# The cross-engine start of the RWKV chunk loop on TensorE, and the wait-holder helpers in the GpSimd S5 loop and the TensorE chunk loop

A Trainium2 kernel in raw Bass, reviewed for correctness before it was run.

## The reference

~~~python
import math
import jax
import jax.numpy as jnp
from jax import lax
import numpy as np
D_MODEL = 1024
BATCH = 1
SEQ = 512
DEPTH = 2
N_META = 16
RMS_EPS = 1e-6
GN_EPS = 64e-5
RWKV_HEADS = 12
RWKV_HEAD_DIM = 64
RWKV_DIM = RWKV_HEADS * RWKV_HEAD_DIM
DECAY_LORA = 64
AAA_LORA = 64
GATE_LORA = 128
RWKV_COLS = 3 * RWKV_DIM + DECAY_LORA + AAA_LORA + GATE_LORA
S5_DIM = D_MODEL - RWKV_DIM
S5_GROUP = 16
S5_GROUPS = S5_DIM // S5_GROUP
S5_STATE = 64
EVEN_IN = RWKV_COLS + S5_DIM
FOX_HEADS = 16
FOX_HEAD_DIM = D_MODEL // FOX_HEADS
ODD_IN = 3 * D_MODEL + FOX_HEADS
Q_BLOCK = 128
D_FF = 2816
CONV_WIDTH = 3
N_EVEN = (DEPTH + 1) // 2
N_ODD = DEPTH // 2
kernel_name = 'hybrid_rwkv7_s5_fox_convffn'
def rms_norm(x, gain):
    xf = x.astype(jnp.float32)
    y = xf * lax.rsqrt(jnp.mean(xf * xf, axis=-1, keepdims=True) + RMS_EPS)
    return (y * gain.astype(jnp.float32)).astype(x.dtype)
def token_shift(p, mu):
    prev = jnp.pad(p, ((0, 0), (1, 0), (0, 0)))[:, :-1]
    return p + (prev - p) * mu
def rwkv7_step(state, inp):
    r_t, w_t, k_t, v_t, kk_t, ka_t = inp
    sa = jnp.einsum('bhvk,bhk->bhv', state, -kk_t)
    state = (state * w_t[:, :, None, :] + sa[..., None] * ka_t[:, :, None, :]
             + v_t[..., None] * k_t[:, :, None, :])
    return state, jnp.einsum('bhvk,bhk->bhv', state, r_t)
def rwkv7_mix(p, mu, w0, w2, a0, a2, g2, k_k, k_a, r_k, ln_w, ln_b):
    bsz, length, _ = p.shape
    hd = (bsz, length, RWKV_HEADS, RWKV_HEAD_DIM)
    p = token_shift(p.astype(jnp.float32), mu)
    splits = [RWKV_DIM, 2 * RWKV_DIM, 3 * RWKV_DIM, 3 * RWKV_DIM + DECAY_LORA,
              3 * RWKV_DIM + DECAY_LORA + AAA_LORA]
    r, k, v, wd, ad, gd = jnp.split(p, splits, axis=-1)
    w = -jax.nn.softplus(-(w0 + jnp.tanh(wd) @ w2)) - 0.5
    decay = jnp.exp(-jnp.exp(w))
    a = jax.nn.sigmoid(a0 + ad @ a2)
    g = jax.nn.sigmoid(gd) @ g2
    kk = (k * k_k).reshape(hd)
    kk = kk / jnp.maximum(jnp.sqrt(jnp.sum(kk * kk, axis=-1, keepdims=True)), 1e-12)
    k = k * (1.0 + (a - 1.0) * k_a)
    r, k, v, decay, a = [t.reshape(hd) for t in (r, k, v, decay, a)]
    xs = tuple(jnp.moveaxis(t, 1, 0) for t in (r, decay, k, v, kk, kk * a))
    state0 = jnp.zeros((bsz, RWKV_HEADS, RWKV_HEAD_DIM, RWKV_HEAD_DIM), jnp.float32)
    _, y = lax.scan(rwkv7_step, state0, xs)
    y = jnp.moveaxis(y, 0, 1)
    mean = jnp.mean(y, axis=-1, keepdims=True)
    var = jnp.mean((y - mean) ** 2, axis=-1, keepdims=True)
    y = ((y - mean) * lax.rsqrt(var + GN_EPS) * ln_w.reshape(RWKV_HEADS, RWKV_HEAD_DIM)
         + ln_b.reshape(RWKV_HEADS, RWKV_HEAD_DIM))
    bonus = jnp.sum(r * k * r_k, axis=-1, keepdims=True) * v
    return (y + bonus).reshape(bsz, length, RWKV_DIM) * g
def complex_linear_combine(e1, e2):
    ar1, ai1, br1, bi1 = e1
    ar2, ai2, br2, bi2 = e2
    return (ar2 * ar1 - ai2 * ai1,
            ar2 * ai1 + ai2 * ar1,
            ar2 * br1 - ai2 * bi1 + br2,
            ar2 * bi1 + ai2 * br1 + bi2)
def s5_mix(u, a_re, a_im, log_dt, b_re, b_im, c_re, c_im, d_skip, glu_w, glu_b):
    bsz, length, _ = u.shape
    f32 = jnp.float32
    uf = u.astype(f32)
    ug = uf.reshape(bsz, length, S5_GROUPS, S5_GROUP)
    a_re = a_re.astype(f32)
    a_im = a_im.astype(f32)
    dt = jnp.exp(log_dt.astype(f32))[:, None]
    mag = jnp.exp(a_re * dt)
    lam_re = mag * jnp.cos(a_im * dt)
    lam_im = mag * jnp.sin(a_im * dt)
    den = a_re * a_re + a_im * a_im
    z_re = ((lam_re - 1.0) * a_re + lam_im * a_im) / den
    z_im = (lam_im * a_re - (lam_re - 1.0) * a_im) / den
    bb_re = z_re[..., None] * b_re - z_im[..., None] * b_im
    bb_im = z_re[..., None] * b_im + z_im[..., None] * b_re
    bu_re = jnp.einsum('gnc,blgc->blgn', bb_re, ug)
    bu_im = jnp.einsum('gnc,blgc->blgn', bb_im, ug)
    shape_a = (1, length, S5_GROUPS, S5_STATE)
    elems = (jnp.broadcast_to(lam_re, shape_a), jnp.broadcast_to(lam_im, shape_a), bu_re, bu_im)
    _, _, h_re, h_im = lax.associative_scan(complex_linear_combine, elems, axis=1)
    y = (jnp.einsum('gcn,blgn->blgc', c_re, h_re)
         - jnp.einsum('gcn,blgn->blgc', c_im, h_im)).reshape(bsz, length, S5_DIM)
    y = jax.nn.gelu(y + d_skip * uf)
    return y * jax.nn.sigmoid(y @ glu_w + glu_b)
def fox_mix(p, b_f, q_gain, k_gain):
    bsz, length, _ = p.shape
    hd = (bsz, length, FOX_HEADS, FOX_HEAD_DIM)
    q, k, v, f_pre = jnp.split(p.astype(jnp.float32), [D_MODEL, 2 * D_MODEL, 3 * D_MODEL], axis=-1)
    q = rms_norm(q.reshape(hd), q_gain)
    k = rms_norm(k.reshape(hd), k_gain)
    v = v.reshape(hd)
    log_f = jax.nn.log_sigmoid(f_pre + b_f)
    cum = jnp.transpose(jnp.cumsum(log_f, axis=1), (0, 2, 1))
    q, k, v = [jnp.transpose(t, (0, 2, 1, 3)) for t in (q, k, v)]
    scale = FOX_HEAD_DIM ** -0.5
    n_blocks = (length - N_META) // Q_BLOCK
    bounds = [(0, N_META)] + [(N_META + i * Q_BLOCK, N_META + (i + 1) * Q_BLOCK)
                              for i in range(n_blocks)]
    outs = []
    for s0, s1 in bounds:
        logits = (jnp.einsum('bhqd,bhkd->bhqk', q[:, :, s0:s1], k[:, :, :s1]) * scale
                  + cum[:, :, s0:s1, None] - cum[:, :, None, :s1])
        causal = jnp.arange(s1)[None, :] <= jnp.arange(s0, s1)[:, None]
        probs = jax.nn.softmax(jnp.where(causal, logits, -jnp.inf), axis=-1)
        outs.append(jnp.einsum('bhqk,bhkd->bhqd', probs, v[:, :, :s1]))
    o = jnp.concatenate(outs, axis=2)
    return jnp.transpose(o, (0, 2, 1, 3)).reshape(bsz, length, D_MODEL)
def conv_gated_mlp(x, w_up, conv_w, conv_b, w_down):
    h = x @ w_up
    h = lax.conv_general_dilated(h, conv_w[:, None, :].astype(h.dtype), (1,),
                                 [(CONV_WIDTH - 1, 0)],
                                 dimension_numbers=('NWC', 'WIO', 'NWC'),
                                 feature_group_count=2 * D_FF) + conv_b
    gate, val = jnp.split(h, 2, axis=-1)
    return (jax.nn.silu(gate) * val) @ w_down
def setup_inputs(seed: int = 0) -> dict:
    key = jax.random.key(seed)
    ks = iter(jax.random.split(key, 40))
    f32 = jnp.float32
    def nrm(shape, scale):
        return scale * jax.random.normal(next(ks), shape, f32)
    n_lin = jnp.arange(RWKV_DIM, dtype=f32) / (RWKV_DIM - 1)
    w0_base = -6.5 + 5.0 * n_lin ** 0.85
    a_im_base = jnp.pi * jnp.arange(S5_STATE, dtype=f32)
    return {
        'x': nrm((BATCH, SEQ, D_MODEL), 1.0),
        'meta_tokens': nrm((N_META, D_MODEL), 1.0),
        'mix_norm': 1.0 + nrm((DEPTH, D_MODEL), 0.02),
        'ffn_norm': 1.0 + nrm((DEPTH, D_MODEL), 0.02),
        'even_w_in': nrm((N_EVEN, D_MODEL, EVEN_IN), D_MODEL ** -0.5),
        'even_w_out': nrm((N_EVEN, D_MODEL, D_MODEL), D_MODEL ** -0.5),
        'rwkv_mu': jax.random.uniform(next(ks), (N_EVEN, RWKV_COLS), f32),
        'rwkv_w0': w0_base[None] + nrm((N_EVEN, RWKV_DIM), 0.1),
        'rwkv_w2': nrm((N_EVEN, DECAY_LORA, RWKV_DIM), 0.1 * DECAY_LORA ** -0.5),
        'rwkv_a0': nrm((N_EVEN, RWKV_DIM), 0.1),
        'rwkv_a2': nrm((N_EVEN, AAA_LORA, RWKV_DIM), AAA_LORA ** -0.5),
        'rwkv_g2': nrm((N_EVEN, GATE_LORA, RWKV_DIM), GATE_LORA ** -0.5),
        'rwkv_k_k': 0.85 + nrm((N_EVEN, RWKV_DIM), 0.02),
        'rwkv_k_a': 1.0 + nrm((N_EVEN, RWKV_DIM), 0.02),
        'rwkv_r_k': nrm((N_EVEN, RWKV_HEADS, RWKV_HEAD_DIM), 0.1),
        'rwkv_ln_w': 1.0 + nrm((N_EVEN, RWKV_DIM), 0.02),
        'rwkv_ln_b': nrm((N_EVEN, RWKV_DIM), 0.02),
        's5_a_re': -0.5 + nrm((N_EVEN, S5_GROUPS, S5_STATE), 0.01),
        's5_a_im': a_im_base[None, None] + nrm((N_EVEN, S5_GROUPS, S5_STATE), 0.01),
        's5_log_dt': jax.random.uniform(next(ks), (N_EVEN, S5_GROUPS), f32,
                                        minval=math.log(1e-3), maxval=math.log(1e-1)),
        's5_b_re': nrm((N_EVEN, S5_GROUPS, S5_STATE, S5_GROUP), (2 * S5_GROUP) ** -0.5),
        's5_b_im': nrm((N_EVEN, S5_GROUPS, S5_STATE, S5_GROUP), (2 * S5_GROUP) ** -0.5),
        's5_c_re': nrm((N_EVEN, S5_GROUPS, S5_GROUP, S5_STATE), S5_STATE ** -0.5),
        's5_c_im': nrm((N_EVEN, S5_GROUPS, S5_GROUP, S5_STATE), S5_STATE ** -0.5),
        's5_d': nrm((N_EVEN, S5_DIM), 1.0),
        's5_glu_w': nrm((N_EVEN, S5_DIM, S5_DIM), S5_DIM ** -0.5),
        's5_glu_b': nrm((N_EVEN, S5_DIM), 0.02),
        'odd_w_in': nrm((N_ODD, D_MODEL, ODD_IN), D_MODEL ** -0.5),
        'odd_w_out': nrm((N_ODD, D_MODEL, D_MODEL), D_MODEL ** -0.5),
        'fox_b_f': jnp.linspace(1.0, 6.0, FOX_HEADS, dtype=f32)[None] + nrm((N_ODD, FOX_HEADS), 0.1),
        'fox_q_gain': 1.0 + nrm((N_ODD, FOX_HEAD_DIM), 0.02),
        'fox_k_gain': 1.0 + nrm((N_ODD, FOX_HEAD_DIM), 0.02),
        'ffn_w_up': nrm((DEPTH, D_MODEL, 2 * D_FF), D_MODEL ** -0.5),
        'ffn_conv_w': nrm((DEPTH, CONV_WIDTH, 2 * D_FF), CONV_WIDTH ** -0.5),
        'ffn_conv_b': nrm((DEPTH, 2 * D_FF), 0.02),
        'ffn_w_down': nrm((DEPTH, D_FF, D_MODEL), D_FF ** -0.5),
    }
def reference(x, meta_tokens, mix_norm, ffn_norm, even_w_in, even_w_out, rwkv_mu, rwkv_w0,
              rwkv_w2, rwkv_a0, rwkv_a2, rwkv_g2, rwkv_k_k, rwkv_k_a, rwkv_r_k, rwkv_ln_w,
              rwkv_ln_b, s5_a_re, s5_a_im, s5_log_dt, s5_b_re, s5_b_im, s5_c_re, s5_c_im, s5_d,
              s5_glu_w, s5_glu_b, odd_w_in, odd_w_out, fox_b_f, fox_q_gain, fox_k_gain,
              ffn_w_up, ffn_conv_w, ffn_conv_b, ffn_w_down):
    bsz = x.shape[0]
    meta = jnp.broadcast_to(meta_tokens[None].astype(x.dtype), (bsz, N_META, D_MODEL))
    h = jnp.concatenate([meta, x], axis=1)
    for layer in range(DEPTH):
        i = layer // 2
        hn = rms_norm(h, mix_norm[layer])
        if layer % 2 == 0:
            p = hn @ even_w_in[i]
            a_out = rwkv7_mix(p[..., :RWKV_COLS], rwkv_mu[i], rwkv_w0[i], rwkv_w2[i],
                              rwkv_a0[i], rwkv_a2[i], rwkv_g2[i], rwkv_k_k[i], rwkv_k_a[i],
                              rwkv_r_k[i], rwkv_ln_w[i], rwkv_ln_b[i])
            b_out = s5_mix(p[..., RWKV_COLS:], s5_a_re[i], s5_a_im[i], s5_log_dt[i],
                           s5_b_re[i], s5_b_im[i], s5_c_re[i], s5_c_im[i], s5_d[i],
                           s5_glu_w[i], s5_glu_b[i])
            mix = jnp.concatenate([a_out, b_out], axis=-1) @ even_w_out[i]
        else:
            p = hn @ odd_w_in[i]
            mix = fox_mix(p, fox_b_f[i], fox_q_gain[i], fox_k_gain[i]) @ odd_w_out[i]
        h = h + mix.astype(h.dtype)
        ffn = conv_gated_mlp(rms_norm(h, ffn_norm[layer]), ffn_w_up[layer], ffn_conv_w[layer],
                             ffn_conv_b[layer], ffn_w_down[layer])
        h = h + ffn.astype(h.dtype)
    return h[:, N_META:]
_drawn_inputs = setup_inputs
def setup_inputs(seed=0):
    import zlib
    import numpy as np
    out = dict(_drawn_inputs(seed))
    spreads = {}
    factors = {'ffn_norm': 2.989,
     'rwkv_w2': 8.0,
     'rwkv_a0': 2.915,
     'rwkv_k_k': 6.699,
     'rwkv_k_a': 4.829,
     'rwkv_ln_w': 5.679,
     'rwkv_ln_b': 5.338,
     's5_a_re': 64.0,
     's5_a_im': 25.928,
     's5_log_dt': 26.88,
     's5_b_re': 36.472,
     's5_b_im': 36.264,
     's5_c_re': 37.632,
     's5_c_im': 35.472,
     's5_glu_b': 34.697,
     'fox_q_gain': 8.0,
     'fox_k_gain': 23.94,
     'ffn_conv_b': 2.911}
    for name, (base, spread) in spreads.items():
        noise = np.random.default_rng([zlib.crc32(name.encode()), seed]).standard_normal(out[name].shape)
        drawn = base * np.exp(spread * noise) if base else spread * noise
        out[name] = jnp.asarray(drawn.astype(out[name].dtype))
    for name, factor in factors.items():
        out[name] = (out[name] * factor).astype(out[name].dtype)
    return out
~~~

## The kernel before

This version failed with a data race:

~~~text
RaceCondition: Single-core race (core 0)
READ(KR_95) without proper synchronization with prior op WRITE(KR_95) which is Pool instruction #67, but this READ is only synchronized with Pool instructions through #65.
Prior Instruction I-588 :  PL TensorCopy wait:S[po_order]>=41 out=[dt.float32@KR_95_set+128:[[1152, 64], [1, 64]]] in=[dt.float32@IDENT_51_set:[[128, 64], [1, 64]]]  update:S[chunk_init]++1
Current Instruction I-1599 :  PE Matmult out=[dt.float32@BK_set:[[4096, 64], [1, 192]]] in=[dt.float32@KR_95_set:[[1152, 64], [1, 192]], dt.float32@BH_96_set:[[384, 64], [1, 64]]] start_tensor_calc=True stop_tensor_calc=True tile_size=(64, 64) tile_position=(0, 0) 
~~~

Parts that the change does not touch are left out, as marked.

~~~python
from contextlib import ExitStack
import math
import concourse.bass as bass
from concourse import mybir
F32 = mybir.dt.float32
F32R = mybir.dt.float32r
ALU = mybir.AluOpType
ACT = mybir.ActivationFunctionType
AXX = mybir.AxisListType.X
ds = bass.ds
P = 128
D_MODEL = 1024
KD = D_MODEL // P
SEQ = 512
N_META = 16
T = SEQ + N_META
HT = T // 2
D_FF = 2816
KF = D_FF // P
RWKV_DIM = 768
PAIRS = RWKV_DIM // P
LORA = 64
S5_TILES = 2
N_STATE_TILES = 8
C = 64
CHUNKS = -(-T // C)
TP = CHUNKS * C
G3 = 3
FOX_PAIRS = 8
QT = 88
NQ = T // QT
RMS_EPS = 1e-6
GN_EPS = 64e-5
DECAY = math.exp(-0.5)
LN_SHIFT = 2.0 ** 30
MASKED = -(2.0 ** 100)
PC_MIX, PC_FFN, PC_MU, PC_W0, PC_A0, PC_KK, PC_KA, PC_RK, PC_LNW, PC_LNB, PC_SD, PC_GLB, PC_ARE, PC_AIM = (
    0, 16, 32, 52, 58, 64, 70, 76, 82, 88, 94, 96, 98, 106)
PC_CONV = 114
CONV_COLS = 4 * 2 * KF
N_PRM = PC_CONV + 2 * CONV_COLS
N_PRM_LOADS = 24
MIXED = (6, 7, 0, 1, 2, 3, 4, 5)
GEMMS = [("in0", 22, KD, 22), ("out0", 8, KD, 8), ("up0", 2 * KF, KD, 2 * KF), ("down0", 16, KF // 2, 8),
# ... lines 45 to 56 left out
def decoder_trunk(nc, a, out, stages=("mix0", "ffn0", "fox", "ffn1")):
    at = plan(stages)
    ctx = ExitStack()
    with ctx:
        base = [16512]
        END = 229368
# ... lines 63 to 82 left out
        H = keep("H", KD, T)
        PRM = keep("PRM", N_PRM)
        IDENT = keep("IDENT", P)
        BONES = keep("BONES", P)
        BONES64 = keep("BONES64", P)
        ONES = keep("ONES", P)
        EPS = keep("EPS", 4)
        GAINS = keep("GAINS", 2)
        MAG = keep("MAG", N_STATE_TILES)
        POW = keep("POW", N_STATE_TILES, 10, 2)
        PCH = keep("PCH", PAIRS, CHUNKS)
        RAW = keep("RAW", 2, KF // 2, P)
        wpos = keep.pos[0]
        WHI = keep("WHI", 2, KF // 2, P, dt=F32R)
        WLO = keep("WLO", 2, KF // 2, P, dt=F32R)
        wend = keep.pos[0]
        hpos = keep.pos[0]
        XNH = keep("XNH", KD, T, dt=F32R)
        XNL = keep("XNL", KD, T, dt=F32R)
        zpos = keep.pos[0]
        z = row(zpos)
        XIN = z("XIN", 5, D_MODEL)
        PRAW = z("PRAW", 6, P)
        SQ = z("SQ", 2, T)
        RST = z("RST", 2, HT)
        NT = z("NT", 2, T)
        z = row(zpos)
        GH = z("GH", KF, T, dt=F32R)
        GL = z("GL", KF, T, dt=F32R)
        CP = z("CP", 2, T + 2)
        CA = z("CA", 2, T)
        SG = z("SG", T)
        GT = z("GT", T)
        z = row(zpos)
        RKV = z("RKV", 20, TP)
        KK = z("KK", PAIRS, TP)
        AA = z("AA", PAIRS, TP)
        SIG = z("SIG", PAIRS, TP)
        r6 = z.pos[0]
        CS = z("CS", PAIRS, TP)
        PP = z("PP", PAIRS, CHUNKS, C + 1)
        UIN = z("UIN", S5_TILES, T)
        tail = z.pos[0]
        PB = put("PB", [P, 2, T + 1], F32, r6)
        DT = put("DT", [P, 2, T], F32, r6 + 2 * (T + 1) * 4 + 24)
        z = row(r6 + 9216)
        WB = z("WB", 2, N_STATE_TILES, P)
        BR = z("BR", 2, N_STATE_TILES, 16)
        BB = z("BB", 2, N_STATE_TILES, 16)
        S5V = z("S5V", 16, N_STATE_TILES)
        assert z.pos[0] <= tail - 4 * S5_TILES * T
        BBM = put("BBM", [P, 2, N_STATE_TILES, P], F32, zpos + 36864)
        U = put("U", [P, 2, N_STATE_TILES, T], F32, hpos)
        W2A2 = put("W2A2", [P, RWKV_DIM], F32, wpos)
        RESET = put("RESET", [P, TP], F32, wpos + 4 * RWKV_DIM)
        G2 = put("G2", [P, RWKV_DIM], F32, wpos)
        GLW = put("GLW", [P, 2, 2 * P], F32, wpos + 4 * RWKV_DIM)
        z = row(wpos)
        KR = z("KR", PAIRS, 3, C)
        BH = z("BH", PAIRS, C)
        KH = z("KH", PAIRS, C)
        VH = z("VH", PAIRS, C)
        MQA = z("MQA", PAIRS, 2, 2, C)
        SS0 = z("SS0", PAIRS, C)
        LVL = z("LVL", 5, P)
# ... lines 148 to 150 left out
        MQ = z("MQ", 2, C)
        assert z.pos[0] <= wend
        z = row(r6)
        AT = z("AT", PAIRS, 2, C)
        XX = z("XX", PAIRS, 2, C)
        XT = z("XT", PAIRS, 2, C)
        TM = z("TM", PAIRS, 2, C)
        BKT = z("BKT", PAIRS, 2, C)
        VT = z("VT", PAIRS, C)
        NG = z("NG", PAIRS, C)
        SA = z("SA", PAIRS, C)
        assert z.pos[0] <= tail - 4 * S5_TILES * T - 8 * T
        FC = put("FC", [P, 2, T], F32, tail - 4 * S5_TILES * T - 8 * T)
# ... lines 164 to 166 left out
        MK = put("MK", [P, 4, P], F32, zpos + 20 * 4 * TP)
        BOTH = put("BOTH", [P, P], F32, wpos + 4 * RWKV_DIM + 4 * TP)
        z = row(r6)
        RS6 = z("RS6", PAIRS, T)
        WC = z("WC", 2, N_STATE_TILES, P)
        CRAW = z("CRAW", 2, 2, 2, C)
# ... lines 173 to 176 left out
        QKV = z("QKV", 24, T)
        FRS = z("FRS", 16, T)
        PTT = z("PTT", 2, NQ, T)
        SS = z("SS", 2, T)
        PR = z("PR", 2, T)
        MX = z("MX", 2)
        SM = z("SM", 2)
        RC = z("RC", 2)
        CM = z("CM", QT)
        CUM = put("CUM", [P, 3, T], F32, zpos + 24 * T * 4 + 16 * T * 4)
        WF = put("WF", [P, KD, 16], F32, zpos + 24 * T * 4 + 16 * T * 4 + 3 * T * 4)
        BF = put("BF", [P, 1], F32, zpos + 24 * T * 4 + 16 * T * 4 + 3 * T * 4 + 512)
        FSQ = put("FSQ", [P, 2, T], F32, zpos + 24 * T * 4 + 16 * T * 4 + 3 * T * 4 + 1024)
        z = row(wpos)
        QS = z("QS", T)
        KS = z("KS", T)
        VF = z("VF", T)
        VS = z("VS", NQ, P)
        CB = z("CB", 2, T)
        RQ = z("RQ", 2, T)
        assert z.pos[0] <= wend
        OT = put("OT", [P, T], F32, zpos + 24 * T * 4)
        OUTB = put("OUTB", [P, 4, D_MODEL], F32, zpos)
        BK = ctx.enter_context(nc.psum_tensor("BK", [P, 8, 512], F32))
        cum_dram = nc.dram_tensor("cum_dram", [16, T], F32, kind="Internal").ap()
        sems = {}
        def S(name):
            if name not in sems:
                sems[name] = ctx.enter_context(nc.semaphore(name))
# ... lines 206 to 321 left out
            if "fox" in stages:
                loads("in1")
                at_least(sp, "ps_free", at["in1"][1] + 24)
                sp.dma_start(WF[:, :, :], a["odd_w_in"][0].rearrange("(k p) n -> p k n", p=P)[:, :, 3 * D_MODEL:]).then_inc(S("wf_in"), 16)
                sp.dma_start(BF[0:16, :], a["fox_b_f"][0].rearrange("(h o) -> h o", o=1)).then_inc(S("wf_in"), 16)
                for s in range(2):
                    load("out1", 0, s)
                at_least(sp, "cum", 1)
                sp.dma_start(cum_dram, CUM[0:16, 0, :]).then_inc(S("cum_out"), 16)
                at_least(sp, "cum_out", 16)
                def bias_rows(i):
                    at_least(sp, "fx_ss", 12 * i)
                    for e in range(2):
                        sp.dma_start(CB[:, e, :], cum_dram[ds(2 * i + e, 1), :].to_broadcast([P, T])).then_inc(S("cb_in"), 16)
                with sp.Fori(0, FOX_PAIRS) as i:
                    bias_rows(i)
                with sp.Fori(1, 4) as i:
                    for s in range(2):
                        load("out1", i, s)
            if "ffn1" in stages:
                loads("up1")
                loads("down1")
            for j in range(4):
                at_least(sp, "o_cp", 2 * j + 2)
                sp.dma_start(out[0, P * j:P * j + P, :], OUTB[:, j, :]).then_inc(S("stored"), 16)
            at_least(sp, "stored", 64)
        @block.gpsimd
        def _(po):
            od = Order(po, "po_order")
            def step(ins):
                od.done(ins)
                od.settle()
            step(po.memset(IDENT[:, :], 0.0))
            po.affine_select(out=IDENT[:, :], in_=IDENT[:, :], compare_op=ALU.not_equal, fill=1.0, base=0,
                             pattern=[[-1, P]], channel_multiplier=1).then_inc(S("ident"), 1)
            at_least(po, "ident", 1)
            for t, v in ((BONES, 1.0), (BONES64, 1.0 / 64)):
                step(po.memset(t[:, :], 0.0))
                step(po.memset(t[0:64, 0:64], v))
                step(po.memset(t[64:128, 64:128], v))
            for i, v in enumerate((RMS_EPS, GN_EPS, 0.5 * math.log(LN_SHIFT))):
                step(po.memset(EPS[:, i:i + 1], v))
            def channel_masks(mk, name):
                step(po.memset(mk[:, :, :], 0.0))
                for e in range(2):
                    for jj in range(4):
                        po.memset(mk[64 * e:64 * e + 64, jj, 16 * (2 * jj + e):16 * (2 * jj + e) + 16], 1.0)\
                            .then_inc(S(name), 1)
                        at_least(po, name, 4 * e + jj + 1)
            channel_masks(MK, "mk")
            po.memset(ONES[:, :], 1.0).then_inc(S("consts"), 1)
            at_least(po, "consts", 1)
            if "mix0" in stages:
                at_least(po, "w_used", 22)
                step(po.memset(MU2[:, :], 1.0))
                step(po.affine_select(out=MU2[:, :], in_=MU2[:, :], compare_op=ALU.is_gt, fill=0.0, base=0,
                                      pattern=[[1, P]], channel_multiplier=-1))
                step(po.memset(MU2[0:64, 64:128], 0.0))
                incl = BOTH[:, :]
                step(po.memset(incl, 1.0))
                step(po.affine_select(out=incl, in_=incl, compare_op=ALU.is_ge, fill=0.0, base=0,
                                      pattern=[[1, P]], channel_multiplier=-1))
                for e in range(2):
                    h = slice(64 * e, 64 * e + 64)
                    step(po.tensor_copy(MQ[h, 0, :], MU2[h, 64 * e:64 * e + 64]))
                    step(po.tensor_copy(MQ[h, 1, :], BOTH[h, 64 * e:64 * e + 64]))
                step(po.memset(M1[:, :], 0.0))
                step(po.memset(M1T[:, :], 0.0))
                m1 = M1[:, :].rearrange("p (q r) -> p q r", r=2)
                m1t = M1T[:, :].rearrange("p (q r) -> p q r", r=2)
                step(po.affine_select(out=m1[:, :, 0], in_=m1[:, :, 0], compare_op=ALU.not_equal, fill=-1.0, base=-1,
                                      pattern=[[-2, 64]], channel_multiplier=1))
                step(po.affine_select(out=m1t[:, :, 1], in_=m1t[:, :, 1], compare_op=ALU.not_equal, fill=-1.0, base=0,
                                      pattern=[[-2, 64]], channel_multiplier=1))
                for n in range(5):
                    b = 2 << n
                    m = LVL[:, n, :].rearrange("p (q r c) -> p q r c", r=2, c=b)
                    step(po.memset(LVL[:, n, :], 0.0))
                    step(po.memset(m[:, :, 0, :], 1.0))
                    step(po.affine_select(out=m[:, :, 0, :], in_=m[:, :, 0, :], compare_op=ALU.is_ge, fill=0.0, base=-b,
                                          pattern=[[-2 * b, 64 // b], [0, b]], channel_multiplier=1))
                    po.affine_select(out=m[:, :, 0, :], in_=m[:, :, 0, :], compare_op=ALU.is_ge, fill=0.0,
                                     base=2 * b - 1, pattern=[[2 * b, 64 // b], [0, b]], channel_multiplier=-1)\
                        .then_inc(S("masks"), 1)
                    at_least(po, "masks", n + 1)
                step(po.memset(RESET[:, :], 1.0))
                po.memset(RESET[:, :].rearrange("p (c t) -> p c t", t=C)[:, :, 0:1], 0.0).then_inc(S("reset"), 1)
                at_least(po, "reset", 1)
                for n, t in enumerate((RKV[:, 0:3 * PAIRS, T:TP], KK[:, :, T:TP], AA[:, :, T:TP], SIG[:, :, T:TP])):
                    po.memset(t, 0.0).then_inc(S("pads"), 1)
                    at_least(po, "pads", n + 1)
                at_least(po, "tilde", 1)
                step(po.memset(SS0[:, :, :], 0.0))
                for e in range(2):
                    h = slice(64 * e, 64 * e + 64)
                    for p in range(PAIRS):
                        po.tensor_copy(KR[h, p, 2, :], IDENT[h, 64 * e:64 * e + 64]).then_inc(S("chunk_init"), 1)
                        at_least(po, "chunk_init", PAIRS * e + p + 1)
                at_least(po, "s5_pow", 1)
                at_least(po, "s5_ucp", 2 * N_STATE_TILES)
                od_loop = od.at
                def powers():
                    po.sem_inc(S("po_turn"), 1)
                def s5_tile(j):
                    od.at = od_loop + PER * j
                    cos, sin = FC[:, 0, :], FC[:, 1, :]
                    t1, t2 = FT1[:, :], FT2[:, :]
                    at_least(po, "s5_out", 2 * j)
                    powers()
                    step(po.memset(FC[:, 0, 0:1], 1.0))
                    powers()
                    step(po.memset(FC[:, 1, 0:1], 0.0))
                    n = 1
                    for lev in range(10):
                        m = min(n, T - n)
                        pc = POW[:, ds(j, 1), lev, 0:1].rearrange("p a b -> p (a b)").to_broadcast([P, m])
                        ps = POW[:, ds(j, 1), lev, 1:2].rearrange("p a b -> p (a b)").to_broadcast([P, m])
                        powers()
                        step(po.tensor_tensor(t1[:, 0:m], cos[:, 0:m], pc, ALU.mult))
                        powers()
                        step(po.tensor_tensor(t2[:, 0:m], sin[:, 0:m], ps, ALU.mult))
                        step(po.tensor_tensor(cos[:, n:n + m], t1[:, 0:m], t2[:, 0:m], ALU.subtract))
                        powers()
                        step(po.tensor_tensor(t1[:, 0:m], sin[:, 0:m], pc, ALU.mult))
                        powers()
                        step(po.tensor_tensor(t2[:, 0:m], cos[:, 0:m], ps, ALU.mult))
                        step(po.tensor_tensor(sin[:, n:n + m], t1[:, 0:m], t2[:, 0:m], ALU.add))
                        n += m
                    ur = U[:, 0, ds(j, 1), :].rearrange("p a t -> p (a t)")
                    ui = U[:, 1, ds(j, 1), :].rearrange("p a t -> p (a t)")
                    powers()
                    step(po.tensor_tensor(t1, ur, sin, ALU.mult))
                    powers()
                    step(po.tensor_tensor(t2, ui, sin, ALU.mult))
                    powers()
                    step(po.tensor_tensor(ur, ur, cos, ALU.mult))
                    powers()
                    step(po.tensor_tensor(ui, ui, cos, ALU.mult))
                    powers()
                    po.tensor_tensor(ur, ur, t2, ALU.add).then_inc(S("s5_in"), 1)
                    at_least(po, "s5_in", 2 * j + 1)
                    powers()
                    po.tensor_tensor(ui, ui, t1, ALU.subtract).then_inc(S("s5_in"), 1)
                    at_least(po, "s5_scan", 2 * j + 2)
                    powers()
                    step(po.tensor_tensor(t1, ur, sin, ALU.mult))
                    powers()
                    step(po.tensor_tensor(t2, ui, sin, ALU.mult))
                    powers()
                    step(po.tensor_tensor(ur, ur, cos, ALU.mult))
                    powers()
                    step(po.tensor_tensor(ui, ui, cos, ALU.mult))
                    powers()
                    po.tensor_tensor(ur, ur, t2, ALU.subtract).then_inc(S("s5_out"), 1)
                    at_least(po, "s5_out", 2 * j + 1)
                    powers()
                    po.tensor_tensor(ui, ui, t1, ALU.add).then_inc(S("s5_out"), 1)
                PER = 2 + 10 * 6 + 4 + 4
                with po.Fori(0, N_STATE_TILES) as j:
                    s5_tile(j)
                od.at = od_loop + PER * N_STATE_TILES
                for g in range(2):
                    at_least(po, f"y_out{g}", CHUNKS)
                    at_least(po, f"state{g}", CHUNKS)
                channel_masks(MK2, "mk2")
            if "fox" in stages:
                at_least(po, "x_lo", x_ready["in1"])
                step(po.memset(CM[:, :], 0.0))
                po.affine_select(out=CM[0:QT, :], in_=CM[0:QT, :], compare_op=ALU.is_ge, fill=MASKED, base=0,
                                 pattern=[[-1, QT]], channel_multiplier=1).then_inc(S("causal"), 1)
                at_least(po, "w_used", at["in1"][0] + 24)
                at_least(po, "ps_free", at["in1"][1] + 24)
                def values(i):
                    at_least(po, "fx_vt", i)
                    po.tensor_copy(VF[:, :], QKV[:, ds(16 + i, 1), :].rearrange("p a t -> p (a t)")).then_inc(S("fx_vf"), 1)
                with po.Fori(0, FOX_PAIRS) as i:
                    values(i)
        @block.tensor
        def _(pe):
            def mm(o, l, r, start=True, stop=True, check=False):
                return pe.matmul(o, l, r, start=start, stop=stop, skip_group_check=check)
            def norm_sums(n):
                for k in range(KD):
                    at_least(pe, "sq", KD * n + k + 1)
                    for h in range(2):
                        x = mm(BK[:, 4 + h, 0:HT], ONES[:, :], SQ[:, k % 2, h * HT:h * HT + HT], k == 0, k == KD - 1)
                    x.then_inc(S("sq_used"), 1)
            def unit(g, i, s, group, slot, start, stop):
                u0, _, _, kn = at[g]
                xh, xl = x_in[g]
                k0 = s * kn if g.startswith("down") else 0
                at_least(pe, "w_lo", u0 + 2 * i + s + 1)
                if start:
                    at_least(pe, "ps_free", group - 1)
                for k in range(kn):
                    for n, (w, x) in enumerate(((WHI, xh), (WHI, xl), (WLO, xh))):
                        for h in range(2):
                            last = mm(BK[:, 2 * slot + h, 0:HT], w[:, s, k, :], x[:, k0 + k, h * HT:h * HT + HT],
                                      start and k == 0 and n == 0, stop and k == kn - 1 and n == 2)
                last.then_inc(S("w_used"), 1)
            def gemm(g):
                u0, q0, units, _ = at[g]
                at_least(pe, "x_lo", x_ready[g])
                if g.startswith("down"):
                    def body(ii):
                        for r in range(2):
                            for s in range(2):
                                unit(g, 2 * ii + r, s, q0 + 2 * ii + r, r, s == 0, s == 1)
                    rounds(pe, KD // 2, body, last=False, first=q0 == 0)
                else:
                    def body(i):
                        for s in range(2):
                            unit(g, i, s, q0 + 2 * i + s, s, True, True)
                    rounds(pe, units // 2, body, last=False, first=q0 == 0)
            at_least(pe, "ident", 1)
            at_least(pe, "consts", 1)
            at_least(pe, "prm_in", 16 * (N_PRM_LOADS + 1))
            at_least(pe, "ldt", 1)
            sizes = (114, 88, 88, 88, 88)
            for t, n in enumerate(sizes):
                pe.transpose(BK[:, t // 4, P * (t % 4):P * (t % 4) + n], PRAW[0:n, t, :], IDENT[0:n, 0:n])
            pe.transpose(BK[:, 1, P:P + 8], PRAW[0:8, 5, :], IDENT[0:8, 0:8]).then_inc(S("prm_t"), 1)
            at_least(pe, "x_in", 80)
            for j in range(5):
                n = N_META if j == 0 else P
                for b in range(2):
                    i = 2 * j + b
                    at_least(pe, "x_cp", i - 1)
                    for k in range(4):
                        x = pe.transpose(BK[:, 2 + i % 2, P * k:P * k + n], XIN[0:n, j, P * (4 * b + k):P * (4 * b + k) + P],
                                         IDENT[0:n, 0:n])
                    x.then_inc(S("x_t"), 1)
            nn = 0
            if "mix0" in stages:
                at_least(pe, "bbm", 1)
                for i in range(2):
                    for j in range(0, N_STATE_TILES, 4):
                        b = 6 + (2 * i + j // 4) % 2
                        at_least(pe, "wb_cp", 2 * i + j // 4 - 1)
                        for jj in range(4):
                            x = pe.transpose(BK[:, b, P * jj:P * jj + P], BBM[:, i, j + jj, :], IDENT[:, :])
                        x.then_inc(S("wb_t"), 1)
                norm_sums(nn); nn += 1
                gemm("in0")
                at_least(pe, "wb_cp", 4)
                at_least(pe, "ps_free", 22)
                for j in range(N_STATE_TILES):
                    for i in range(2):
                        n = 2 * j + i
                        at_least(pe, "s5_ucp", n - 1)
                        for h in range(2):
                            x = mm(BK[:, 4 + 2 * (n % 2) + h, 0:HT], WB[:, i, j, :], UIN[:, j // 4, h * HT:h * HT + HT])
                        x.then_inc(S("s5_bum"), 1)
                at_least(pe, "lora_in", 32)
                at_least(pe, "lora_act", 1)
                for m in range(PAIRS):
                    for i in range(2):
                        n = 2 * m + i
                        at_least(pe, "lora_cp", n - 1)
                        r = slice(LORA * i, LORA * i + LORA)
                        for h in range(2):
                            x = mm(BK[:, 2 * (n % 2) + h, 0:HT], W2A2[r, P * m:P * m + P], RKV[r, 18, h * HT:h * HT + HT])
                        x.then_inc(S("lora_mm"), 1)
                for m in range(PAIRS):
                    at_least(pe, "kk_sq", m + 1)
                    at_least(pe, "kk_max", m - 1)
                    for h in range(2):
                        x = mm(BK[:, 4 + 2 * (m % 2) + h, 0:HT], BONES[:, :], CS[:, m, h * HT:h * HT + HT])
                    x.then_inc(S("kk_sum"), 1)
                for m in range(PAIRS):
                    at_least(pe, "rk", m + 1)
                    at_least(pe, "bonus", m - 1)
                    for h in range(2):
                        x = mm(BK[:, 2 * (m % 2) + h, 0:HT], BONES[:, :], SIG[:, m, h * HT:h * HT + HT])
                    x.then_inc(S("bonus_mm"), 1)
                def identities():
                    pe.sem_inc(S("pe_turn"), 1)
                def chunk(c):
                    for p in range(PAIRS):
                        g = p // G3
                        if p % G3 == 0:
                            at_least(pe, f"stage{g}", c + 1)
                        if p == 0:
                            at_least(pe, "v_stage", c + 1)
                        if isinstance(c, int) and c == 0:
                            at_least(pe, "ph_out", p - 1)
                        else:
                            at_least(pe, "ph_out", PAIRS * c + p - 1)
                        identities()
                        b = p % 2
                        for e in range(2):
                            h = slice(64 * e, 64 * e + 64)
                            mm(BK[h, b, 0:192], BH[h, p, :], KR[h, p, :, :])
                            mm(BK[h, b, 192:384], KH[h, p, :], KR[h, p, :, :])
                            mm(BK[h, b, 384:448], KR[h, p, 0, :], BH[h, p, :])
                            x = mm(BK[h, b, 448:512], VH[h, p, :], KR[h, p, 2, :])
                        x.then_inc(S("ph"), 1)
                    for n in range(5):
                        for g in range(2):
                            at_least(pe, f"x_up{g}", 6 * c + n + 1)
                            for q in range(G3):
                                p = G3 * g + q
                                x = mm(BK[:, 2 + 3 * g, P * q:P * q + P], AT[:, p, :, :], XX[:, p, :, :])
                            x.then_inc(S(f"t_mm{g}"), 1)
                        for g in range(2):
                            at_least(pe, f"t_mask{g}", 5 * c + n + 1)
                            for q in range(G3):
                                p = G3 * g + q
                                if n < 4:
                                    mm(BK[:, 3 + 3 * g, P * q:P * q + P], XT[:, p, :, :], TM[:, p, :, :])
                                x = mm(BK[:, 4 + 3 * g, P * q:P * q + P], TM[:, p, :, :], XT[:, p, :, :])
                            x.then_inc(S(f"x_mm{g}"), 1)
                    for g in range(2):
                        at_least(pe, f"x_up{g}", 6 * c + 6)
                        at_least(pe, f"state{g}", c)
                        at_least(pe, "ph_out", PAIRS * c + G3 * (g + 1))
                        identities()
                        for q in range(G3):
                            p = G3 * g + q
                            for e in range(2):
                                h = slice(64 * e, 64 * e + 64)
                                o = BK[h, 2 + 3 * g, C * q:C * q + C]
                                mm(o, KR[h, p, 0, :], SS0[h, p, :], True, False)
                                x = mm(o, MQA[h, p, 1, 0, :], VT[h, p, :], False, True)
                        x.then_inc(S(f"g_mm{g}"), 1)
                    for g in range(2):
                        at_least(pe, f"g_cp{g}", c + 1)
                        identities()
                        for q in range(G3):
                            p = G3 * g + q
                            for e in range(2):
                                h = slice(64 * e, 64 * e + 64)
                                x = mm(BK[h, 3 + 3 * g, C * q:C * q + C], XT[h, p, e, :], NG[h, p, :])
                        x.then_inc(S(f"sa_mm{g}"), 1)
                    for g in range(2):
                        at_least(pe, f"sa_cp{g}", c + 1)
                        identities()
                        for q in range(G3):
                            p = G3 * g + q
                            for e in range(2):
                                h = slice(64 * e, 64 * e + 64)
                                o = BK[h, 4 + 3 * g, C * q:C * q + C]
                                mm(o, SS0[h, p, :], KR[h, p, 1, :], True, False)
                                mm(o, SA[h, p, :], MQA[h, p, 0, 1, :], False, False)
                                mm(o, VT[h, p, :], MQA[h, p, 1, 1, :], False, True)
                                o = BK[h, 2 + 3 * g, C * q:C * q + C]
                                mm(o, BKT[h, p, 0, :], SA[h, p, :], True, False)
                                x = mm(o, BKT[h, p, 1, :], VT[h, p, :], False, True)
                        x.then_inc(S(f"y_mm{g}"), 1)
                rounds(pe, CHUNKS, chunk, first=True, last=False)
                at_least(pe, "post_in", 16 * 6)
                for i in range(2):
                    for t in range(2):
                        x = pe.transpose(BK[:, 0, P * (2 * i + t):P * (2 * i + t) + P],
                                         CRAW[:, i, t, :, :], IDENT[:, :])
                x.then_inc(S("c_t"), 1)
                at_least(pe, "wc", 2)
                at_least(pe, "s5_out", 2 * N_STATE_TILES)
                for t in range(2):
                    for h in range(2):
                        n = 0
                        for jj in range(4):
                            for i in range(2):
                                x = mm(BK[:, 1 + 2 * t + h, 0:HT], WC[:, i, 4 * t + jj, :],
                                       U[:, i, 4 * t + jj, h * HT:h * HT + HT], n == 0, n == 7)
                                n += 1
                    x.then_inc(S("s5_ymm"), 1)
                at_least(pe, "s5_gelu", 2)
                for t in range(2):
                    for h in range(2):
                        for k in range(2):
                            x = mm(BK[:, 1 + 2 * t + h, 0:HT], GLW[:, k, P * t:P * t + P], UIN[:, k, h * HT:h * HT + HT],
                                   k == 0, k == 1)
                    x.then_inc(S("glu_mm"), 1)
                at_least(pe, "y_out0", CHUNKS)
                at_least(pe, "y_out1", CHUNKS)
                for m in range(PAIRS):
                    at_least(pe, "gn_d", m - 1)
                    if m == 1:
                        at_least(pe, "glu_sg", 2)
                    for h in range(2):
                        x = mm(BK[:, (6 if m % 2 == 0 else 4) + h, 0:HT], BONES64[:, :], KK[:, m, h * HT:h * HT + HT])
                    x.then_inc(S("gn_mean"), 1)
                for m in range(PAIRS):
                    at_least(pe, "gn_sq", m + 1)
                    at_least(pe, "gn_ln", m - 1)
                    for h in range(2):
                        x = mm(BK[:, 2 * (m % 2) + h, 0:HT], BONES64[:, :], AA[:, m, h * HT:h * HT + HT])
                    x.then_inc(S("gn_var"), 1)
                for m in range(PAIRS):
                    at_least(pe, "mx", m + 1)
                    for h in range(2):
                        x = mm(BK[:, 4 + 2 * (m % 2) + h, 0:HT], G2[:, P * m:P * m + P], RKV[:, 19, h * HT:h * HT + HT])
                    x.then_inc(S("gate_mm"), 1)
                gemm("out0")
            if "ffn0" in stages:
                norm_sums(nn); nn += 1
                gemm("up0")
                gemm("down0")
            if "fox" in stages:
                norm_sums(nn); nn += 1
                gemm("in1")
                at_least(pe, "wf_in", 32)
                for h in range(2):
                    n = 0
                    for k in range(KD):
                        for x_part in (XNH, XNL):
                            x = mm(BK[0:16, 4 + h, 0:HT], WF[:, k, :], x_part[:, k, h * HT:h * HT + HT].bitcast(F32),
                                   n == 0, n == 2 * KD - 1)
                            n += 1
                x.then_inc(S("f_mm"), 1)
                def qk_sums(i):
                    at_least(pe, "fx_sq", 2 * i + 2)
                    at_least(pe, "fx_ln", i)
                    for e in range(2):
                        for h in range(2):
                            x = mm(BK[:, 2 * e + h, 0:HT], BONES64[:, :], FSQ[:, e, h * HT:h * HT + HT])
                    x.then_inc(S("fx_sum"), 1)
                at_least(pe, "ps_free", at["in1"][1] + 24)
                with pe.Fori(0, FOX_PAIRS) as i:
                    qk_sums(i)
                at_least(pe, "causal", 1)
                at_least(pe, "f_act", 1)
                def pair(i):
                    at_least(pe, "fx_vf", i + 1)
                    at_least(pe, "fx_pt", 12 * i)
                    for j in range(NQ):
                        x = pe.transpose(BK[0:QT, 4 + j // 3, P * (j % 3):P * (j % 3) + P], VF[:, QT * j:QT * j + QT],
                                         IDENT[:, :])
                    x.then_inc(S("fx_vt"), 1)
                    at_least(pe, "fx_k", i + 1)
                    def scores(t):
                        e, j = divmod(t, NQ)
                        h = slice(64 * e, 64 * e + 64)
                        at_least(pe, "fx_ss", 12 * i + t - 1)
                        n = QT * (j + 1)
                        b = 2 * (t % 2)
                        top = j >= 3
# ... lines 760 to 1066 left out
        def _(ve):
# ... lines 1068 to 1179 left out
            if "mix0" in stages:
# ... lines 1181 to 1324 left out
                PER = 3 * PAIRS + 2 + 2
                def chunk(c, s5):
# ... lines 1327 to 1336 left out
                    if isinstance(c, int) and c == 0:
                        at_least(ve, "chunk_init", 2 * PAIRS)
                    for p in range(PAIRS):
                        at_least(ve, "ph", PAIRS * c + p + 1)
# ... lines 1341 to 1442 left out
            if "fox" in stages:
# ... lines 1444 to 1458 left out
                PER = 12 * 1
# ... lines 1460 to 1510 left out
_INS = ['x', 'meta_tokens', 'mix_norm', 'ffn_norm', 'even_w_in', 'even_w_out', 'rwkv_mu', 'rwkv_w0', 'rwkv_w2',
# ... lines 1512 to 1515 left out
_OUTS = [((1, SEQ, D_MODEL), 'float32')]
def kernel(**inputs):
# ... lines 1518 to 1523 left out
    for name in _INS:
        a = _np.ascontiguousarray(inputs[name])
        arrays[f"in_{name}_dram"] = a
        args[name] = nc.dram_tensor(f"in_{name}_dram", a.shape, _mybir.dt.from_np(a.dtype), kind="ExternalInput").ap()
    shape, dtype = _OUTS[0]
    o = nc.dram_tensor("out_0_dram", shape, _mybir.dt.from_np(_np.dtype(dtype)), kind="ExternalOutput").ap()
# ... lines 1530 to 1533 left out
~~~

## The change

The two helpers `powers` and `identities`, which only increment an otherwise unused semaphore on their own engine, get the common name `own_wait`, since their job is to give a preceding wait an instruction of its own. TensorE now also waits once, before the first chunk, until GpSimd has finished all twelve identity copies into slot 2 of `KR`. That wait stands in front of the peeled first chunk and the loop, so every later chunk inherits it.

~~~diff
--- before.py
+++ after.py
@@ -419,63 +419,63 @@
                         at_least(po, "chunk_init", PAIRS * e + p + 1)
                 at_least(po, "s5_pow", 1)
                 at_least(po, "s5_ucp", 2 * N_STATE_TILES)
                 od_loop = od.at
-                def powers():
+                def own_wait():
                     po.sem_inc(S("po_turn"), 1)
                 def s5_tile(j):
                     od.at = od_loop + PER * j
                     cos, sin = FC[:, 0, :], FC[:, 1, :]
                     t1, t2 = FT1[:, :], FT2[:, :]
                     at_least(po, "s5_out", 2 * j)
-                    powers()
+                    own_wait()
                     step(po.memset(FC[:, 0, 0:1], 1.0))
-                    powers()
+                    own_wait()
                     step(po.memset(FC[:, 1, 0:1], 0.0))
                     n = 1
                     for lev in range(10):
                         m = min(n, T - n)
                         pc = POW[:, ds(j, 1), lev, 0:1].rearrange("p a b -> p (a b)").to_broadcast([P, m])
                         ps = POW[:, ds(j, 1), lev, 1:2].rearrange("p a b -> p (a b)").to_broadcast([P, m])
-                        powers()
+                        own_wait()
                         step(po.tensor_tensor(t1[:, 0:m], cos[:, 0:m], pc, ALU.mult))
-                        powers()
+                        own_wait()
                         step(po.tensor_tensor(t2[:, 0:m], sin[:, 0:m], ps, ALU.mult))
                         step(po.tensor_tensor(cos[:, n:n + m], t1[:, 0:m], t2[:, 0:m], ALU.subtract))
-                        powers()
+                        own_wait()
                         step(po.tensor_tensor(t1[:, 0:m], sin[:, 0:m], pc, ALU.mult))
-                        powers()
+                        own_wait()
                         step(po.tensor_tensor(t2[:, 0:m], cos[:, 0:m], ps, ALU.mult))
                         step(po.tensor_tensor(sin[:, n:n + m], t1[:, 0:m], t2[:, 0:m], ALU.add))
                         n += m
                     ur = U[:, 0, ds(j, 1), :].rearrange("p a t -> p (a t)")
                     ui = U[:, 1, ds(j, 1), :].rearrange("p a t -> p (a t)")
-                    powers()
+                    own_wait()
                     step(po.tensor_tensor(t1, ur, sin, ALU.mult))
-                    powers()
+                    own_wait()
                     step(po.tensor_tensor(t2, ui, sin, ALU.mult))
-                    powers()
+                    own_wait()
                     step(po.tensor_tensor(ur, ur, cos, ALU.mult))
-                    powers()
+                    own_wait()
                     step(po.tensor_tensor(ui, ui, cos, ALU.mult))
-                    powers()
+                    own_wait()
                     po.tensor_tensor(ur, ur, t2, ALU.add).then_inc(S("s5_in"), 1)
                     at_least(po, "s5_in", 2 * j + 1)
-                    powers()
+                    own_wait()
                     po.tensor_tensor(ui, ui, t1, ALU.subtract).then_inc(S("s5_in"), 1)
                     at_least(po, "s5_scan", 2 * j + 2)
-                    powers()
+                    own_wait()
                     step(po.tensor_tensor(t1, ur, sin, ALU.mult))
-                    powers()
+                    own_wait()
                     step(po.tensor_tensor(t2, ui, sin, ALU.mult))
-                    powers()
+                    own_wait()
                     step(po.tensor_tensor(ur, ur, cos, ALU.mult))
-                    powers()
+                    own_wait()
                     step(po.tensor_tensor(ui, ui, cos, ALU.mult))
-                    powers()
+                    own_wait()
                     po.tensor_tensor(ur, ur, t2, ALU.subtract).then_inc(S("s5_out"), 1)
                     at_least(po, "s5_out", 2 * j + 1)
-                    powers()
+                    own_wait()
                     po.tensor_tensor(ui, ui, t1, ALU.add).then_inc(S("s5_out"), 1)
                 PER = 2 + 10 * 6 + 4 + 4
                 with po.Fori(0, N_STATE_TILES) as j:
                     s5_tile(j)
@@ -593,10 +593,11 @@
                     at_least(pe, "bonus", m - 1)
                     for h in range(2):
                         x = mm(BK[:, 2 * (m % 2) + h, 0:HT], BONES[:, :], SIG[:, m, h * HT:h * HT + HT])
                     x.then_inc(S("bonus_mm"), 1)
-                def identities():
+                def own_wait():
                     pe.sem_inc(S("pe_turn"), 1)
+                at_least(pe, "chunk_init", 2 * PAIRS)
                 def chunk(c):
                     for p in range(PAIRS):
                         g = p // G3
                         if p % G3 == 0:
@@ -606,9 +607,9 @@
                         if isinstance(c, int) and c == 0:
                             at_least(pe, "ph_out", p - 1)
                         else:
                             at_least(pe, "ph_out", PAIRS * c + p - 1)
-                        identities()
+                        own_wait()
                         b = p % 2
                         for e in range(2):
                             h = slice(64 * e, 64 * e + 64)
                             mm(BK[h, b, 0:192], BH[h, p, :], KR[h, p, :, :])
@@ -634,9 +635,9 @@
                     for g in range(2):
                         at_least(pe, f"x_up{g}", 6 * c + 6)
                         at_least(pe, f"state{g}", c)
                         at_least(pe, "ph_out", PAIRS * c + G3 * (g + 1))
-                        identities()
+                        own_wait()
                         for q in range(G3):
                             p = G3 * g + q
                             for e in range(2):
                                 h = slice(64 * e, 64 * e + 64)
@@ -645,18 +646,18 @@
                                 x = mm(o, MQA[h, p, 1, 0, :], VT[h, p, :], False, True)
                         x.then_inc(S(f"g_mm{g}"), 1)
                     for g in range(2):
                         at_least(pe, f"g_cp{g}", c + 1)
-                        identities()
+                        own_wait()
                         for q in range(G3):
                             p = G3 * g + q
                             for e in range(2):
                                 h = slice(64 * e, 64 * e + 64)
                                 x = mm(BK[h, 3 + 3 * g, C * q:C * q + C], XT[h, p, e, :], NG[h, p, :])
                         x.then_inc(S(f"sa_mm{g}"), 1)
                     for g in range(2):
                         at_least(pe, f"sa_cp{g}", c + 1)
-                        identities()
+                        own_wait()
                         for q in range(G3):
                             p = G3 * g + q
                             for e in range(2):
                                 h = slice(64 * e, 64 * e + 64)
~~~

## The check

The check is the build for the chip, then a run in the instruction-level simulator with its race detector on. The run must end, and the outputs must be finite and agree with the reference within bounds. The ways it can end:

A. it passes
B. a data race: two accesses to the same memory (SBUF, PSUM or DRAM) that nothing orders, a PSUM bank conflict among them
C. a semaphore race: a wait that different increments can meet, or an increment or clear that is not ordered with a wait and can change what the wait sees
D. deadlock or hang: instructions wait on each other for ever, whether the build finds the cycle, the simulator stops, or the run times out
E. NaN or inf turns up in an output or on the way
F. wrong values: finite, but they differ from the reference by more than the check allows
G. a read of memory that was never written or still holds another tile's data, or an access out of bounds
H. the build refuses the kernel: no space, an operand or instruction that the hardware rules do not allow, or a check of the builder such as low-precision accumulation
I. the chip stops the program with an error

## The review, before the run

**`KR` slot 2, the reported race.** GpSimd writes it with `po.tensor_copy(KR[h, p, 2, :], IDENT[h, ...]).then_inc(S("chunk_init"), 1)`, over 2 halves × 6 pairs = 12 increments. TensorE reads it in `mm(BK[h, b, 0:192], BH[h, p, :], KR[h, p, :, :])`, in the `KH` product, and in the `VH` product with `KR[h, p, 2, :]`. The new `at_least(pe, "chunk_init", 2 * PAIRS)` waits for 12, so every copy has landed.

The wait sits before `rounds(pe, CHUNKS, chunk, first=True, last=False)`. It therefore precedes both the first chunk and the loop trips. Nothing shown rewrites slot 2 during the chunk loop, so one wait serves all nine chunks.

**`SS0`.** GpSimd clears it with `step(po.memset(SS0[:, :, :], 0.0))`, and `step` settles before the first copy. The failing trace shows that copy carrying `wait:S[po_order]>=41`. Counting the `step` calls up to and including this memset gives 41. A wait for 12 on `chunk_init` therefore also orders the memset before TensorE's `SS0` reads in `g_mm` and `y_mm`. In chunk 0, `at_least(pe, f"state{g}", c)` holds nothing.

**Deadlock from the new wait.** Before the copies GpSimd waits on `w_used` 22, its own semaphores and `tilde` 1. In the failing run the first copy had already executed when TensorE reached its first chunk matmul (pair 0, half 0). So `tilde` does not need any chunk work from TensorE. The other eleven copies wait only on `chunk_init` itself, with targets `PAIRS * e + p + 1` = 1 to 11. VectorE already waits for the same 12 in chunk 0 before its first `ph` wait.

**Semaphore counts.** `chunk_init` has one producer, each increment is waited for before the next, and it stops at 12. `pe_turn` gains 6 + 2 + 2 + 2 = 12 per chunk, 108 in all. `po_turn` gains 54 per tile, 432 in all. No shown line waits on either, so their increments cannot satisfy a wait wrongly.

**The helper as wait holder.** A wait placed before `pe.sem_inc` blocks TensorE's sequencer, so the matmuls that follow are issued after it. The PSUM page's warning that a trailing nop's increment does not signal completion does not bite here. Nothing uses `pe_turn` or `po_turn` as a completion signal; the real signals stay on `x.then_inc(...)`.

**GpSimd S5 loop.** `POW` is covered by `at_least(po, "s5_pow", 1)` and `U` by `s5_ucp` 16, both before the loop. `PER = 2 + 10 * 6 + 4 + 4` = 70 matches the 70 `step` calls per tile, so `od.at` stays right. Each tile adds two to `s5_in` and two to `s5_out`. The next tile's `2 * j` wait covers the last update of the previous one. Level 9 has n = 512 and m = 16, which ends at T = 528.

**PSUM reuse in the first phase.** Pair 0 of chunk c waits for `PAIRS * c - 1`. That covers pair 4 of the previous chunk, the last user of bank 0. Pair 1 waits for 6c, which covers pair 5 in bank 1. Within a chunk `p - 1` keeps two banks in flight.

**Shapes and numerics.** No operand, shape, dtype or arithmetic line changes.

**Least trusted place.** The earlier run stopped at the first chunk matmul. The rest of the chunk loop, the `y_out` reads of banks 4 and 7 against the next chunk's `x_mm`, and the fox stage were therefore not exercised by it. Much of the VectorE and ScalarE code that orders these places is left out. The new wait can only strengthen ordering there, so a failure would have to be latent elsewhere. The large fox gains also leave some numerical risk in the softmax.

Chances: A 0.70, B 0.14, C 0.02, D 0.04, E 0.02, F 0.05, G 0.01, H 0.02, I 0.00.

Forecast: A

## The result

The version passed the check.

## Why

Apart from the renaming, the two versions differ in one line: TensorE's new wait `at_least(pe, "chunk_init", 2 * PAIRS)`. The renaming to `own_wait` keeps each body and each call site, so the instructions it emits are the same. The version without the wait stopped on a race on `KR`, and the version with it passed. That pair of runs decides the main question.

**`KR` slot 2.** GpSimd makes twelve copies with `po.tensor_copy(KR[h, p, 2, :], IDENT[h, 64 * e:64 * e + 64]).then_inc(S("chunk_init"), 1)`. After each copy it waits for that copy's own count, `PAIRS * e + p + 1`. A value of 12 therefore means that all twelve copies have finished. TensorE now waits for 12 before any matmul of the chunk loop.

Before the change VectorE already waited for 12, but it did so in front of `at_least(ve, "ph", PAIRS * c + p + 1)`. That holds back the consumer of the matmul, not the matmul. In chunk 0, `at_least(pe, "ph_out", p - 1)` asks for -1 and 0 at pairs 0 and 1, so it held neither of them.

**The count of twelve.** The copies run through all six pairs for the lower half before the upper half. A wait for `PAIRS` would leave the copies at partitions 64 to 127 unordered against the `e = 1` matmuls of pairs 0 and 1. That slip is not run.

**`SS0`.** The failing trace prints `wait:S[po_order]>=41` on the first copy. The 41st `step` call in code order is `step(po.memset(SS0[:, :, :], 0.0))`. The new wait therefore also orders the zeroing of `SS0` before the chunk loop reads it. In chunk 0, `at_least(pe, f"state{g}", c)` asks for 0 and orders nothing. Whether the `x_up` and `ph_out` waits already carried that order from VectorE's wait cannot be seen in the lines shown.

**Placement.** Of its waits on other engines, in code order, GpSimd first stands at `at_least(po, "w_used", 22)`, later at `at_least(po, "tilde", 1)`, and then makes the copies. TensorE supplies `w_used` from `gemm("in0")`, and the new wait stands after that GEMM, the LoRA products and the bonus products. A wait for 12 in front of `gemm("in0")` would leave TensorE waiting for copies while GpSimd waited for that GEMM's units. That deadlock is not run.

In the failing run the copy was already the prior operation when the chunk matmul came. This indicates that `tilde` needs no chunk work, and the pass confirms that nothing hangs.

**One wait for nine chunks.** The wait stands before `rounds(pe, CHUNKS, chunk, first=True, last=False)`. It therefore precedes every trip, and no line shown rewrites slot 2 inside the loop.

**Helpers.** `po_turn` and `pe_turn` have no waiter in the lines shown. The completion signals remain on the matmuls and the GpSimd operations themselves.

**Not settled.** No run has the wait without the renaming, a smaller count, or another position. The orders for `KR` slots 0 and 1, the PSUM evacuations by VectorE and ScalarE, and much of the fox stage lie in lines left out above. For those the pass is the only evidence.

## On a chip

The pass covers the simulator's timing and arithmetic, and no chip run is shown. In the code the new order rests on increments attached to the copies themselves, which the Trainium skill's page on the GPSIMD engine describes as firing only when the data has landed in SBUF. The numerical margin on silicon stays open, since no chip run is shown.

## The review in hindsight

The forecast was right. The deciding step was to read the twelve increments against the wait for 12, and to place that wait before `rounds(...)`, where it covers both the peeled first chunk and the loop trips.

Counting the `step` calls to 41 was a useful check. It showed that the same wait covers the zeroing of `SS0`, which the race report did not name and which chunk 0's `state` wait does not order.

The deadlock argument used the trace well: the copy was already the prior operation, so `tilde` could not depend on a chunk matmul. The code order of `w_used` on GpSimd and `gemm("in0")` on TensorE would have made the same point for the first of GpSimd's two waits on other engines.

The review could have said why VectorE's existing wait on `chunk_init` did not help. It stands behind the `stage` increments that release TensorE's first chunk, and no signal from behind it reaches TensorE before the racing read, so it could not order that read, and TensorE had no wait on `chunk_init` of its own.

## What to carry to other kernels

When one engine initialises a buffer once and several engines use it, check that each reading engine has its own path to the initialiser's semaphore before its first read. A wait on the engine that consumes the reader's result comes too late if no signal from behind that wait reaches the reader before its read. Make the awaited value cover every piece of the initialisation, and place the wait before a peeled first trip but after any work on the same engine that the initialiser itself waits for. Then look at neighbouring one-time writes in the same stretch of code, since a race report names one pair of accesses and says nothing about the others.
